# A change to a kernel

A Trainium2 kernel in raw Bass. Each change is traced through the code before it is run; then its result is given, and at the end why.

## The inputs

From the reference program:

~~~python
D_MODEL = 1024
BATCH = 1
SEQ = 128
DEPTH = 2
DEC_BATCH = 1
DEC_SEQ = 256
PAST_LEN = 128
GRID_W = 64
HEAD_DIM = 64
NA_HEADS = 4
NA_WIN_H = 8
NA_WIN_W = 16
MLA_HEADS = 6
MLA_Q_RANK = 256
MLA_KV_RANK = 128
MLA_NOPE_DIM = 64
MLA_ROPE_DIM = 32
MLA_V_DIM = 64
MLA_QK_DIM = MLA_NOPE_DIM + MLA_ROPE_DIM
SWA_HEADS = 6
SWA_KV_HEADS = 2
SWA_WINDOW = 128
ROPE_BASE = 10000.0
Q_BLOCK = 128
N_EXPERTS = 16
N_EXPERT_GROUPS = 4
EXPERTS_PER_GROUP = N_EXPERTS // N_EXPERT_GROUPS
TOP_K = 2
D_EXPERT = 512
RMS_EPS = 1e-6
N_MOD = 6
NA_IN = 3 * NA_HEADS * HEAD_DIM
MLA_IN = MLA_Q_RANK + MLA_KV_RANK + MLA_ROPE_DIM
SWA_IN = (SWA_HEADS + 2 * SWA_KV_HEADS) * HEAD_DIM
IN_WIDTH = NA_IN + MLA_IN + SWA_IN
MIX_WIDTH = NA_HEADS * HEAD_DIM + MLA_HEADS * MLA_V_DIM + SWA_HEADS * HEAD_DIM
kernel_name = "hybrid_prefix_flow_trunk_step"
~~~

The reference program's inputs, by name, type and shape:

~~~text
x_prompt: float32 [1, 128, 1024]
x_sample: float32 [1, 256, 1024]
c: float32 [1, 1024]
cache_na_k: float32 [1, 2, 128, 4, 64]
cache_na_v: float32 [1, 2, 128, 4, 64]
cache_mla_ckv: float32 [1, 2, 128, 128]
cache_mla_kpe: float32 [1, 2, 128, 32]
cache_swa_k: float32 [1, 2, 128, 2, 64]
cache_swa_v: float32 [1, 2, 128, 2, 64]
c_ctx: float32 [1024]
w_ada: float32 [2, 1024, 6144]
b_ada: float32 [2, 6144]
g_attn: float32 [2, 1024]
w_in: float32 [2, 1024, 1824]
g_mla_q: float32 [2, 256]
w_mla_qb: float32 [2, 256, 576]
g_mla_kv: float32 [2, 128]
w_mla_kvb: float32 [2, 128, 768]
na_rpb: float32 [2, 4, 15, 31]
swa_sink: float32 [2, 6]
w_out: float32 [2, 1024, 1024]
g_ffn: float32 [2, 1024]
w_router: float32 [1024, 16]
b_router: float32 [16]
w_gate: float32 [2, 16, 1024, 512]
w_up: float32 [2, 16, 1024, 512]
w_down: float32 [2, 16, 512, 1024]
g_final: float32 [1024]
~~~

## The kernel

This version passes the check below. Parts that the changes do not touch are left out, as marked.

~~~python
from contextlib import ExitStack
import numpy as np
import concourse.bass as bass
from concourse import mybir
F32 = mybir.dt.float32
F32R = mybir.dt.float32r
BF16 = mybir.dt.bfloat16
I32 = mybir.dt.int32
ALU = mybir.AluOpType
ACT = mybir.ActivationFunctionType
AX = mybir.AxisListType
P = 128
# ... lines 13 to 28 left out
NE, NG, EPG, TOPK = 16, 4, 4, 2
# ... lines 30 to 37 left out
BIG = 2048.0
TW = 2 * GW
DRS = 2 * GR - 1
SLOTS = 6
CW = 4096
N_ADA, N_IN, N_OUT = 12, 4, 2
PASSES = NT
MOE_CH = 3 * NE
# ... lines 46 to 58 left out
LAYER_AT = [0, MOE_AT[0] + MOE_CH]
assert all((a + b) % SLOTS == 0 for a, b in zip(MOE_AT, LAYER_AT)) and LAYER_AT[1] % SLOTS == 0
# ... lines 61 to 70 left out
def constants():
# ... lines 72 to 111 left out
    put("before", np.tile((e[None, :] < e[:, None]).astype(np.float32).reshape(1, 16), (P, 1)))
    put("tokid", i[:, None] + P * np.arange(NT)[None, :] - BIG)
# ... lines 114 to 117 left out
def ada_in_step(i):
    if i % 2 or i // 2 > len(ADA_ATT):
        return []
    k = i // 2
    return [f"A{x}{c}" for x, c in ADA_ATT[k:k + 1]] + ([f"B{x}{c}" for x, c in ADA_ATT[k - 1:k]] if k else [])
# ... lines 123 to 125 left out
def job_order():
    order = ["vecA", "vecB"] + [f"x{t}{h}" for t in range(NT) for h in range(2)]
    for l in range(DEPTH):
# ... lines 129 to 132 left out
        for i in range(NS + LAG_PV):
            if i < NS:
                n.append(f"S{i}")
            n += ENTRY.get(i, [])
            if l == 0:
                n += ada_in_step(i)
            if 0 <= i - LAG_T < NS:
# ... lines 140 to 156 left out
        before = {busy[k] for k in taken if busy[k] is not None}
# ... lines 158 to 164 left out
STEPS = [(pair, t) for pair in PAIR_ORDER for t in range(NT)]
NS = len(STEPS)
# ... lines 167 to 182 left out
def build(nc, A, C_dram, O):
    with ExitStack() as ctx:
        def sb(name, shape, dt=F32):
            return ctx.enter_context(nc.sbuf_tensor(name, shape, dt))
        def both(name, shape):
            with ExitStack() as first:
                plain = first.enter_context(nc.sbuf_tensor(name, shape, F32))
            return plain, sb(name + "_r", shape, F32R)
        def sem(name):
            return ctx.enter_context(nc.semaphore(name))
        ring, ring_r = zip(*(both(f"ring{i}", [P, CW]) for i in range(SLOTS)))
        cst = sb("cst", [P, KEPT_W])
        zT = sb("zT", [P, KT, T])
        hT = sb("hT", [P, KT, T])
        vT = sb("vT", [P, 2, P])
        modT = sb("modT", [P, DEPTH, 48, 2])
        gain = sb("gain", [P, 2, KT, 2])
        sil = sb("sil", [P, 3, 16])
        sil32 = sb("sil32", [P, KT, 32])
        arow = sb("arow", [P, 512])
        identb = sb("identb", [P, P], BF16)
        swab = sb("swab", [P, 2 * TS], BF16)
        sinks = sb("sinks", [P, DEPTH, SH])
        ns = sb("ns", [P, 6, NT])
        st = sb("st", [P, 4, 6, 2])
        nsink = sb("nsink", [P, DEPTH, 3, 2])
        wr = sb("wr", [P, KT, NE])
# ... lines 210 to 217 stand in the diff
        wkvb = sb("wkvb", [P, MH * (ND + VD)])
        WORK = 16384
        work, work_r = both("work", [P, WORK])
        at = [0]
        def carve(n, base=None, src=work):
            if base is not None:
                at[0] = base
            a = at[0]
            at[0] += n
            assert at[0] <= WORK, at[0]
            return src[:, a:a + n]
        def c3(v, a):
            return v.rearrange("p (a b) -> p a b", a=a)
        xrows = c3(carve(NT * D, 0), NT)
        vecs = c3(carve(2 * P), 2)
        swaf = carve(2 * TS)
        qna = c3(carve(2 * T, 0), 2)
        kna = c3(carve(2 * TK), 2)
        vna = c3(carve(4 * NAH * HD), 4)
        kpeT = carve(TK)
        mq = c3(carve(MH * T), MH)
        mk_at = at[0]
        mk = c3(carve(MH * TK), MH)
        mv = c3(carve(4 * MH * VD), 4)
        swq = c3(carve(3 * T), 3)
        swk = carve(TK)
# ... lines 244 to 339 left out
        s_oneh = sem("s_oneh")
        s_slotp = sem("s_slotp")
        s_slot = sem("s_slot")
        s_gcol = sem("s_gcol")
        s_rest = sem("s_rest")
        s_g = [sem(f"s_g{i}") for i in range(2)]
        s_xt = sem("s_xt")
        s_xh = sem("s_xh")
        s_xs = sem("s_xs")
        s_hi = sem("s_hi")
        s_lo = sem("s_lo")
        s_hu = sem("s_hu")
        s_gd = sem("s_gd")
        s_gu = sem("s_gu")
        s_sg = sem("s_sg")
        s_a = sem("s_a")
        s_at = sem("s_at")
        s_ah = sem("s_ah")
        s_as = sem("s_as")
        s_y = sem("s_y")
        s_ys = sem("s_ys")
# ... lines 361 to 364 left out
        s_gf = {(l, p): [sem(f"s_g_{l}{p}{i}") for i in range(2)] for l in range(DEPTH) for p in range(1, PASSES)}
        s_scf = {(l, p): [sem(f"s_sc_{l}{p}{i}") for i in range(2)] for l in range(DEPTH) for p in range(1, PASSES)}
        s_further = sem("s_further")
        s_land = [sem(f"s_land{i}") for i in range(SLOTS)]
        s_land2 = [sem(f"s_landf{i}") for i in range(SLOTS)]
        s_fill = [sem(f"s_fill{b}") for b in range(NB)]
        s_evac = [sem(f"s_evac{b}") for b in range(NB)]
        def wait(eng, s, v):
            if isinstance(v, int) and v <= 0:
                return
            eng.wait_ge(s, v)
# ... lines 376 to 399 left out
                self.n += 1
                ins.then_inc(self.s, 1)
                self.eng.wait_ge(self.s, self.n)
        def landed(l, k):
            slot, n = k % SLOTS, LAYER_AT[l] + k
            more = sum(parts - 1 for l2 in range(l + 1) for name, parts in PARTS.items()
                       for at_ in [STREAM[l2].index(name)] if at_ % SLOTS == slot and LAYER_AT[l2] + at_ <= n)
            return slot, 16 * (n // SLOTS + 1 + more)
        def arrived(eng, l, name):
            slot, v = landed(l, STREAM[l].index(name))
            eng.wait_ge(s_land[slot], v)
            return ring[slot][:]
        def sel(cond):
            return slice(TP, T) if cond == 0 else slice(0, TP)
        def further_passes(eng, most, run, skip, p=1):
            with eng.If(most > P * p):
                run(p)
                if p + 1 < PASSES:
                    further_passes(eng, most, run, skip, p + 1)
            with eng.Else():
                skip(p, PASSES - p)
        block = ctx.enter_context(nc.Block())
        def place(e_half, kind):
            pos = 3 * (1 + e_half) - 1 + kind
            return pos % SLOTS, pos // SLOTS
        def moe_land(l, p, slot, use):
# ... lines 426 to 432 stand in the diff
            if isinstance(e, int) and e in (0, NE):
                return first + (kind if e == 0 else MOE_CH - 1)
            return 3 * e - 1 + kind + first
        def gathers(l, p):
            return (s_g, [l * k for k in G_PASS]) if p == 0 else (s_gf[l, p], [0, 0])
        def scatters(l, p):
            return (s_sc, l * SC_PASS) if p == 0 else (s_scf[l, p], 0)
        def last_reader(l, k):
            kind, *x = STREAM[l][k]
            if kind == "ada":
                return (l, f"A{x[0]}{x[1]}")
            return (l, {"in": ("nak1", "nav2", "swv2", "swq2"), "out": ("op3", "op7")}[kind][x[0]])
        def ring_after_experts(sp, slot, n):
            s, back = ((s_gu, 1), (s_y, 2), (s_gd, 0), (s_gu, 0), (s_y, 1), (s_y, 0))[slot]
            sp.wait_ge(s, n * NE - back)
        wg_d = A["w_gate"].rearrange("l e (p k) n -> l e p (k n)", p=P)
        wu_d = A["w_up"].rearrange("l e (p k) n -> l e p (k n)", p=P)
        wd_d = A["w_down"].rearrange("l e (p k) n -> l e p (k n)", p=P)
        @block.sync
        def _(sp):
            sp.dma_start(cst[:], C_dram[:, 0:KEPT_W]).then_inc(s_const, 16)
            row = 0
            for name, n in (("b_ada", DEPTH * 48), ("g_attn", DEPTH * KT), ("g_ffn", DEPTH * KT)):
                sp.dma_start(vecs[row:row + n, 0, :], A[name].rearrange("l (j p) -> (l j) p", p=P)).then_inc(s_vec, 16)
                row += n
            sp.dma_start(vecs[0:8, 1, :], A["c"].rearrange("o (j p) -> (o j) p", p=P)).then_inc(s_vec, 16)
# ... lines 459 to 465 left out
            def chunk(l, k, parts):
                slot = k % SLOTS
                if k >= SLOTS:
                    is_filled(sp, last_reader(l, k - SLOTS))
                elif l > 0:
                    if k == 4:
                        sp.wait_ge(s_yl[NT - 1], 16 * l)
                    ring_after_experts(sp, slot, PASSES * (l - 1) + 1)
# ... lines 474 to 506 left out
            for l in range(DEPTH):
# ... lines 508 to 518 left out
                def stream(p):
                    n = PASSES * l + p
                    def before(slot):
                        if p == 0:
                            is_filled(sp, last_reader(l, MOE_AT[l] - SLOTS + slot))
# ... lines 524 to 529 left out
                    def step(i, u):
                        e = 2 * i + 1 + u
                        for kind, (w, s, back) in enumerate(((wg_d, s_gd, 1), (wu_d, s_gu, 1), (wd_d, s_y, 2))):
                            slot, use = place(u, kind)
                            if isinstance(i, int) and i == 0 and use == 0:
                                before(slot)
                            elif isinstance(i, int) and i == 0:
                                sp.wait_ge((s_gd, s_gu)[slot], n * NE + 1)
                            else:
                                sp.wait_ge(s, e + n * NE - back)
                            load(l, p, slot, use, w, e - (kind == 2))
                    step(0, 0)
                    step(0, 1)
                    with sp.Fori(1, NE // 2 - 1) as i:
                        step(i, 0)
                        step(i, 1)
                    step(NE // 2 - 1, 0)
                    sp.wait_ge(s_gd, n * NE + NE - 1)
# ... lines 548 to 553 left out
                def skip_streams(p, many):
                    for s in s_land2:
                        wait(sp, s, 16 * (MOE_CH // SLOTS) * ((PASSES - 1) * l + p - 1))
                        for _ in range(many):
                            sp.sem_inc(s, 16 * MOE_CH // SLOTS)
# ... lines 559 to 568 left out
        def _(pe):
# ... lines 570 to 615 left out
            for l in range(DEPTH):
# ... lines 617 to 750 left out
                def turn(i):
                    fill_begin((l, f"T{i}"))
                    b = two_banks((l, f"T{i}"), 512)
                    for s in range(2):
                        pe.wait_ge(s_nrm, 2 * (l * NS + i) + s + 1)
# ... lines 756 to 758 left out
                def values(i):
# ... lines 760 to 764 left out
                    if t == 0:
                        wait(pe, s_o, l * 8 + i // 3 - 1)
# ... lines 767 to 774 left out
                for i in range(NS + LAG_PV):
                    if i < NS:
                        scores(i)
                    entry(i)
                    for j in ada_in_step(i) if l == 0 else []:
                        ada(j)
                    if 0 <= i - LAG_T < NS:
# ... lines 782 to 813 left out
                for j in route[3:5]:
                    ada(j)
                pe.wait_ge(s_mask, l + 1)
                m = rw[:, 4, :].rearrange("p (t e) -> p t e", t=NT)
                b = fill_begin((l, "rank"))
                for t in range(NT):
                    for t2 in range(t):
                        mm(b[:, t * NE:(t + 1) * NE], ones, m[:, t2, :], start=(t2 == 0), stop=False)
                    last = mm(b[:, t * NE:(t + 1) * NE], cv("tri"), m[:, t, :], start=(t == 0), stop=True)
                filled((l, "rank"), last)
                for t in range(NT):
                    last = mm(banks[7][:, 0:NE], ones, m[:, t, :], start=(t == 0), stop=(t == NT - 1))
                last.then_inc(s_counted, 1)
                for j in route[5:]:
                    ada(j)
                for bk in range(NB):
                    pe.wait_ge(s_evac[bk], sum(JOB[j][0] == bk for j in LIST[:LIST.index((l, "y00") if l else (1, BETWEEN[0]))]))
                def experts(p):
                    n = PASSES * l + p
                    for q in range(NG):
                        pe.wait_ge(s_oneh, n * NG + q + 1)
                        for t in range(NT):
                            for e in range(EPG):
                                c = e * 4
                                last = mm(bS[q][:, c:c + 4], onehot[:, q % 2, t, e, :], vals[:, t, q * EPG + e, :],
                                          start=(t == 0 and e == 0), stop=(t == NT - 1), skip_group_check=True)
# ... lines 840 to 846 stand in the diff
                    def product(outs, x_hi, x_lo, slot, m, done):
                        nk = CW // 512 // len(outs)
                        hi, lo = (w.rearrange("p (k b n) -> p k b n", k=nk, n=512) for w in (w_hi[:, slot % 2, :], ring_r[slot][:]))
                        pe.wait_ge(s_hi, m + 1)
                        for half, b in enumerate(outs):
                            for k in range(nk):
                                mm(b[:], x_hi[:, k, :], hi[:, k, half, :], start=(k == 0), stop=False)
                                last = mm(b[:], x_lo[:, k, :], hi[:, k, half, :], start=False, stop=False)
                        last.then_inc(s_hu, 1)
                        pe.wait_ge(s_lo, m + 1)
                        for half, b in enumerate(outs):
                            for k in range(nk):
# ... lines 859 to 865 stand in the diff
                    def down(e, slot):
                        pe.wait_ge(s_as, n * NE + e + 1)
                        wait(pe, s_ys, n * NE + e)
                        product(bY, aT_hi, aT_lo, slot, chunk_no(l, p, e + 1, 2), s_y)
                    def turn_a(e):
                        pe.wait_ge(s_a, n * NE + e + 1)
                        for k in range(4):
                            last = turn_(bA[:, k * P:(k + 1) * P], sa[:, k::4], ident)
                        last.then_inc(s_at, 1)
                    g0, g1 = gathers(l, p)[1]
                    tokens(0, 0, g0 + 16)
                    pe.wait_ge(s_slot, NG * n + 3)
                    gate_up(0, (0, 1))
# ... lines 879 to 888 stand in the diff
                    step(0, 1)
# ... lines 890 to 908 stand in the diff
                        pe.wait_ge(s_ys, done * NE)
                    ada(j, 1)
                pe.wait_ge(s_ys, done * NE)
                for t in range(NT):
                    pe.wait_ge(s_ysum, l * NT + t + 1)
                    for h in range(2):
                        turn4((l, f"y{t}{h}"), lambda k: yl[:, t, 0, (4 * h + k) * P:(4 * h + k + 1) * P])
                    if t:
                        for h in range(2):
                            piece_sums(l + 1, t - 1, h)
                    for j in BETWEEN_ROWS if (l, t) == (0, 0) else []:
                        ada(j, 1)
                for h in range(2):
                    piece_sums(l + 1, NT - 1, h)
                for j in BETWEEN_SUMS if l == 0 else []:
                    ada(j, 1)
            spread("nfb", roots_before(DEPTH, 0) + 1)
            for h in range(2):
                if h == 0:
                    pe.wait_ge(s_hv, 4 * norm_no(DEPTH, 0) + 1)
                else:
                    read_out(pe, "nfb")
                for t in range(NT):
                    turn4(f"fo{t}{h}", lambda k: hT[:, 4 * h + k, t * P:(t + 1) * P])
        @block.scalar
        def _(act):
# ... lines 935 to 972 left out
            for l in range(DEPTH):
# ... lines 974 to 1023 left out
                def exps(i):
                    pair, t = STEPS[i]
                    n = P if t == 0 else T
                    r = i % 4
                    if i >= 3:
                        is_filled(act, (l, f"T{i - 3}"))
                    if i == 0:
                        is_filled(act, (l, "mq5"))
                    if i == 1:
                        act.wait_ge(s_qkv, 3 * (l + 1))
                        is_filled(act, (l, "rows1"))
                    if i == 2:
                        act.wait_ge(s_kpr, l + 1)
                        is_filled(act, (l, "rows2"))
                    act.wait_ge(s_max, l * NS + i + 1)
                    take(act, (l, f"S{i}"))
                    b = two_banks((l, f"S{i}"), n)
                    for s in range(2):
                        ins = A_(pr[(2 * i + s) % 6][:, 0:n], b[:, s], ACT.Exp, bias=st[:, r, 0, s:s + 1],
                                 accum_out=st[:, r, 1, s:s + 1])
                    evac((l, f"S{i}"), ins)
                    if pair >= 5:
                        A_(st[:, r, 3, :], st[:, r, 2, :], ACT.Exp).then_inc(s_snk, 1)
                def turned(i):
                    n = P if STEPS[i][1] == 0 else T
                    if i >= 2:
                        act.wait_ge(s_pv, l * NS + i - 1)
                    take(act, (l, f"T{i}"))
# ... lines 1052 to 1062 stand in the diff
                    ada_row(l, j)
                modulate(l, 1)
                if l + 1 < DEPTH:
                    act.wait_ge(s_bmw, 16 * (l + 2))
                copy((l, "router"), rlog, T)
                read_out(act, (l, "routerT"))
                A_(rw[:, 0, :], rw[:, 0, :], ACT.Exp, scale=-1.0).then_inc(s_rexp, 1)
                for t in range(NT):
                    copy((l, f"hr{t}0"), hrow[t][:, 0:512], 512)
                    copy((l, f"hr{t}1"), hrow[t][:, 512:1024], 512)
                    read_out(act, (l, f"hr{t}1"))
                    act.dma_start(hscr[t * P:(t + 1) * P, :], hrow[t]).then_inc(s_hscr, 16)
                for j in route[3:]:
                    ada_row(l, j)
                def experts(p):
                    n = PASSES * l + p
                    def upper(e, kind, slot, i=0, use=0):
                        m = chunk_no(l, p, e, kind)
                        s, v = moe_land(l, p, slot, use)
                        act.wait_ge(s, v + 16 * i)
                        if not (isinstance(e, int) and e == 0):
                            act.wait_ge(s_hu, m - 1)
# ... lines 1085 to 1091 stand in the diff
                    def silu(e):
                        act.wait_ge(s_gd, n * NE + e + 1)
                        wait(act, s_at, n * NE + e)
                        A_(sa, bG[:], ACT.Silu).then_inc(s_sg, 1)
                    def turned_upper(e):
                        act.wait_ge(s_at, n * NE + e + 1)
                        wait(act, s_y, n * NE + e)
                        A_(aT_hi, bA[:].rearrange("p (k s) -> p k s", k=4), ACT.Copy).then_inc(s_ah, 1)
                    def rows_out(e, par, stored):
                        act.wait_ge(s_y, n * NE + e + 1)
                        wait(act, scatters(l, p)[0][par], stored)
                        A_(ysb[:, par, 0:512], bY[0][:], ACT.Copy)
                        A_(ysb[:, par, 512:1024], bY[1][:], ACT.Copy).then_inc(s_ys, 1)
                    wait(act, s_y, n * NE)
                    upper(0, 0, 0)
                    upper(0, 1, 1)
                    tokens_upper(0)
                    upper(1, 0, place(0, 0)[0], 0, place(0, 0)[1])
                    silu(0)
                    tokens_upper(1)
                    upper(1, 1, place(0, 1)[0], 0, place(0, 1)[1])
                    turned_upper(0)
                    def step(i, u, last=False):
                        e = 2 * i + 1 + u
                        slot, use = place(u, 2)
                        upper(e, 2, slot, i, use)
                        silu(e)
# ... lines 1119 to 1128 stand in the diff
                    step(0, 1)
                    with act.Fori(1, NE // 2 - 1) as i:
# ... lines 1131 to 1144 stand in the diff
                act.wait_ge(s_sc[1], (l + 1) * SC_PASS)
                act.wait_ge(s_further, (PASSES - 1) * (l + 1))
                for t in range(NT):
                    act.dma_start(yl[:, t], yscr.rearrange("(k t p) d -> t p k d", k=TOPK, p=P)[t]).then_inc(s_yl[t], 16)
                for j in BETWEEN_LAST + BETWEEN_ROWS if l == 0 else []:
                    ada_row(1, j)
            piece_squares(lambda t, h: (DEPTH - 1, f"y{t}{h}"))
            for t in range(NT):
                copy(f"fo{t}0", xrows[:, t, 0:512], 512)
        @block.vector
        def _(v):
            tt, ts, stt, tc = (nc.vector.tensor_tensor, nc.vector.tensor_scalar, nc.vector.scalar_tensor_tensor,
                               nc.vector.tensor_copy)
            chain = Chain(v, s_chainv)
            v.wait_ge(s_const, 16)
            tc(identb[:], ident)
            v.wait_ge(s_swaf, 16)
            tc(swab[:], swaf)
            for name, i, n in (("vecA", 0, P), ("vecB", 1, 30)):
                b = take(v, name)
                evac(name, tc(vT[:, i, 0:n], b[:, 0:n]))
            read_out(v, "vecB")
            tc(sil[:, 0, :], vT[:, 1, 0:16]).then_inc(s_silx, 1)
            v.wait_ge(s_silx, 2)
            chain(ts(sil[:, 2, :], sil[:, 1, :], 1.0, None, ALU.add))
            chain(nc.vector.reciprocal(sil[:, 1, :], sil[:, 2, :]))
# ... lines 1171 to 1178 left out
            def rsqrt(j, nfeat):
# ... lines 1180 to 1191 left out
                chain(ts(ns[:, 4, :].bitcast(I32), x.bitcast(I32), 1, None, ALU.logical_shift_right))
                ts(xh, x, -0.5, None, ALU.mult)
                chain(ts(y.bitcast(I32), ns[:, 4, :].bitcast(I32), -1.0, 1597463007.0, ALU.mult, ALU.add))
# ... lines 1195 to 1242 left out
            for l in range(DEPTH):
# ... lines 1244 to 1336 left out
                def out(nth):
# ... lines 1338 to 1340 left out
                    v.wait_ge(s_pv, l * NS + 3 * (nth + 1))
                    tc(hT[:, pair, :], bO[nth % 2][:, 0:T]).then_inc(s_o, 1)
                for i in range(NS + LAG_PV + 1):
                    if i < NS:
                        top(i)
                    if 1 <= i <= NS:
                        norm(i - 1)
                    for j in ada_in_step(i) if l == 0 else []:
# ... lines 1349 to 1397 left out
                beaten(R[3], R[5], NT * NG)
                chain(ts(R[5], R[5], TOPK - 0.5, None, ALU.is_lt))
                chain(tt(R[6], R[3], R[5], ALU.mult))
                chain(nc.vector.tensor_reduce(R[7][:, 0:NT * NG], g4(R[6]), AX.X, ALU.add))
                beaten(R[7][:, 0:NT * NG], R[8][:, 0:NT * NG], NT)
                chain(ts(R[8][:, 0:NT * NG], R[8][:, 0:NT * NG], 0.5, None, ALU.is_lt))
                tt(g4(R[4]), g4(R[5]), R[8][:, 0:NT * NG].unsqueeze(2).to_broadcast([P, NT * NG, EPG]), ALU.mult)\
# ... lines 1405 to 1414 left out
                chain(tt(cmp1, spread4(R[4], "i"), before.unsqueeze(1).to_broadcast([P, NT * NG, EPG, EPG]), ALU.mult))
# ... lines 1416 to 1425 left out
                def experts(p):
                    n = PASSES * l + p
                    if p:
                        ts(rank, rank, -float(P), None, ALU.add).then_inc(s_rest, 1)
                        v.wait_ge(s_rest, (PASSES - 1) * l + p)
                        v.wait_ge(s_y, n * NE)
                        for k in range(2):
                            v.wait_ge(gathers(l, p - 1)[0][k], gathers(l, p - 1)[1][k] + G_PASS[k])
                            v.wait_ge(scatters(l, p - 1)[0][k], scatters(l, p - 1)[1] + SC_PASS)
                    rk = te(rank)
                    def slots(q):
                        v.wait_ge(s_slotp, NG * n + q + 1)
                        sl = bS[q][:, 0:4 * EPG].rearrange("p (e c) -> p e c", c=4)
                        c = slice(EPG * q, EPG * (q + 1))
                        ts(idxg[:, c], sl[:, :, 0], BIG, None, ALU.add)
                        ts(idxs[:, c], sl[:, :, 1], BIG, None, ALU.add)
                        nc.vector.tensor_reduce(gsl[:, c], sl[:, :, 2:4], AX.X, ALU.add).then_inc(s_slot, 1)
                    for q in range(NG):
                        if q >= 2:
                            slots(q - 2)
                        for t in range(NT):
                            ins = tt(onehot[:, q % 2, t], cv("iota").unsqueeze(1).to_broadcast([P, EPG, P]),
                                     rk[:, t, q * EPG:(q + 1) * EPG].unsqueeze(2).to_broadcast([P, EPG, P]), ALU.is_equal)
                        ins.then_inc(s_oneh, 1)
                    slots(NG - 2)
                    def rest(e, kind, slot):
                        m = chunk_no(l, p, e, kind)
# ... lines 1453 to 1459 stand in the diff
                        ins.then_inc(s_xs, 1)
                    def activate(e, par):
                        tc(gcol[:, par:par + 1], gsl[:, e:e + 1] if isinstance(e, int) else gsl[:, bass.ds(e, 1)]).then_inc(s_gcol, 1)
                        v.wait_ge(s_gcol, n * NE + e + 1)
                        v.wait_ge(s_gu, n * NE + e + 1)
                        v.wait_ge(s_sg, n * NE + e + 1)
                        stt(sa, bU[:], gcol[:, par:par + 1], sa, ALU.mult, ALU.mult).then_inc(s_a, 1)
                    def turned_rest(e):
                        v.wait_ge(s_ah, n * NE + e + 1)
                        tt(aT_lo, bA[:].rearrange("p (k s) -> p k s", k=4), aT_hi.bitcast(F32), ALU.subtract).then_inc(s_as, 1)
                    rest(0, 0, 0)
                    slots(NG - 1)
                    tokens_rest(0)
                    if p == 0:
                        v.wait_ge(s_counted, l + 1)
                        chain(nc.vector.tensor_reduce(cnt[:, 0:1], banks[7][:, 0:NE], AX.X, ALU.max))
                        tc(cnti[:, 0:1], cnt[:, 0:1]).then_inc(s_cnt, 1)
                    v.wait_ge(s_slot, NG * (n + 1))
                    rest(0, 1, 1)
                    activate(0, 0)
                    tokens_rest(1)
                    rest(1, 0, place(0, 0)[0])
                    turned_rest(0)
                    rest(1, 1, place(0, 1)[0])
                    def step(i, u, last=False):
# ... lines 1485 to 1493 stand in the diff
                    step(0, 0)
                    step(0, 1)
                    with v.Fori(1, NE // 2 - 1) as i:
# ... lines 1497 to 1509 stand in the diff
                def add_rows(t):
                    v.wait_ge(s_yl[t], 16 * (l + 1))
                    tt(yl[:, t, 0, :], yl[:, t, 0, :], yl[:, t, 1, :], ALU.add).then_inc(s_ysum, 1)
                for j in BETWEEN_LAST if l == 0 else []:
                    ada(1, j)
                add_rows(0)
                for t in range(NT):
                    cond = 1 if t == 0 else 0
                    for h in range(2):
                        if h and t + 1 < NT:
                            add_rows(t + 1)
                            for j in BETWEEN_ROWS if (l, t) == (0, 0) else []:
                                ada(1, j)
                        b = take(v, (l, f"y{t}{h}"))
                        for k in range(4):
                            x = zT[:, 4 * h + k, t * P:(t + 1) * P]
                            ins = stt(x, b[:, k * P:(k + 1) * P], modT[:, l, 40 + 4 * h + k, cond:cond + 1], x, ALU.mult, ALU.add)
                        evac((l, f"y{t}{h}"), ins)
                read_out(v, (l, "y21"))
            rsqrt((DEPTH, 0), D)
            normalise_last("nfb")
            for t in range(NT):
                b = take(v, f"fo{t}1")
                evac(f"fo{t}1", tc(xrows[:, t, 512:1024], b[:]))
        @block.gpsimd
        def _(g):
# ... lines 1536 to 1542 stand in the diff
            g.dma_start(brt[:], A["b_router"].rearrange("(o e) -> o e", o=1).to_broadcast([P, NE])).then_inc(s_bs, 16)
            g.dma_start(wr[:], A["w_router"].rearrange("(k p) e -> p k e", p=P)).then_inc(s_bs, 16)
            for i in range(DEPTH * NAH):
                g.dma_start(bpad[DRS * i:DRS * (i + 1), GW - NWW:GW + NWW - 1],
                            A["na_rpb"][i // NAH, i % NAH, NWH - GR:NWH + GR - 1, :]).then_inc(s_bp, 16)
            g.wait_ge(s_bp, 16 * DEPTH * NAH)
            def masked_bias(l):
                for qr in range(GR):
                    for h in range(NAH):
                        src = bass.AP(bscr.tensor, ((l * NAH + h) * DRS + GR - 1 - qr) * GW * TW + GW - 1,
                                      [[TW - 1, GW], [GW * TW, GR], [1, GW]])
                        dst = bm_made[GW * (qr % 2):GW * (qr % 2 + 1), NAH * (qr // 2) + h, :]
                        g.dma_start(dst.rearrange("p (r c) -> p r c", r=GR), src).then_inc(s_bmd, 16)
                g.wait_ge(s_bmd, 16 * GR * NAH * (l + 1))
                b3 = bm_made.rearrange("p h (r c) -> p (h r) c", c=GW)
                nc.gpsimd.tensor_tensor(b3, b3, cv("colmask").unsqueeze(1).to_broadcast([P, 2 * NAH * GR, GW]), ALU.add)\
                    .then_inc(s_masked, 1)
                g.wait_ge(s_masked, l + 1)
                g.dma_start(bmscr[:, l, :], bm_made.rearrange("p h n -> p (h n)")).then_inc(s_bmw, 16)
                g.wait_ge(s_bmw, 16 * (l + 1))
            for l in range(DEPTH):
                is_filled(g, (0, "cq0") if l == 0 else (l - 1, "y21"))
                if l == 0:
                    read_out(g, "vecB")
                chain(nc.gpsimd.memset(ckp[:, 0:ND], 0.0))
                for dst, src in ((cnk, A["cache_na_k"][0, l].rearrange("t h d -> t (h d)")), (cck, A["cache_mla_ckv"][0, l]),
# ... lines 1569 to 1573 left out
                g.dma_start(wkvb[:], A["w_mla_kvb"][l]).then_inc(s_lat, 16)
                if l == 0:
                    nrow = DEPTH * NAH * DRS
                    g.dma_start(bscr.rearrange("r (q c) -> r q c", q=GW), bpad[0:nrow, :].unsqueeze(1).to_broadcast([nrow, GW, TW]))\
                        .then_inc(s_bscr, 16)
                    g.wait_ge(s_bscr, 16)
                    masked_bias(0)
                read_out(g, (l, "cache2"))
                g.dma_start(bm.rearrange("p h n -> p (h n)"), bmscr[:, l, :]).then_inc(s_bm, 16)
                g.wait_ge(s_kr, l + 1)
                nc.gpsimd.tensor_copy(mk[ND:QKD, :, :], kpeT[ND:QKD, :].unsqueeze(1).to_broadcast([RD, MH, TK])).then_inc(s_kpr, 1)
                read_out(g, (l, "rows2"))
                for name, src in (("new_na_k", rows_o[:, 0:2 * P]), ("new_mla_ckv", rows_o[:, 2 * P:3 * P]),
                                  ("new_swa_k", rows_o[:, 3 * P:4 * P]), ("new_mla_kpe", rows_o[:, 4 * P:4 * P + RD]),
                                  ("new_na_v", vna[:, 0, :]), ("new_swa_v", swv[:, 0, :])):
                    dst = O[name][0, l]
                    if len(dst.shape) == 3:
                        dst = dst.rearrange("t h d -> t (h d)")
                    g.dma_start(dst, src).then_inc(s_store, 16)
                g.wait_ge(s_bs, 16 * 4)
                g.wait_ge(s_o, 8 * (l + 1))
                nc.gpsimd.memset(wr32[:, :, NE:32], 0.0).then_inc(s_wr, 1)
                nc.gpsimd.tensor_copy(wr32[:, :, 0:NE], wr[:]).then_inc(s_wr, 1)
                if l + 1 < DEPTH:
                    masked_bias(l + 1)
                g.wait_ge(s_hscr, 16 * NT * (l + 1))
# ... lines 1600 to 1608 stand in the diff
                        if e < 2:
                            continue
                        g.wait_ge(s_ys, n * NE + e - 1)
                        g.indirect_dma_start(yscr, bass.IndirectOffsetOnAxis(ap=idxs[:, e - 2:e - 1], axis=0), ysb[:, e % 2, :], None,
                                             bounds_check=bound_y, oob_is_err=False).then_inc(scatters(l, p)[0][e % 2], 16)
                experts(0)
                g.wait_ge(s_cnt, l + 1)
                most = g.value_load(cnti[0:1, 0:1], min_val=0, max_val=T)
                def experts_and_scatters(p):
                    experts(p)
                    for k in range(2):
                        g.wait_ge(gathers(l, p)[0][k], G_PASS[k])
                        g.wait_ge(scatters(l, p)[0][k], SC_PASS)
                    g.sem_inc(s_further, 1)
                further_passes(g, most, experts_and_scatters, lambda p, many: g.sem_inc(s_further, many))
INS = ["x_prompt", "x_sample", "c", "cache_na_k", "cache_na_v", "cache_mla_ckv", "cache_mla_kpe", "cache_swa_k",
       "cache_swa_v", "c_ctx", "w_ada", "b_ada", "g_attn", "w_in", "g_mla_q", "w_mla_qb", "g_mla_kv", "w_mla_kvb", "na_rpb",
       "swa_sink", "w_out", "g_ffn", "w_router", "b_router", "w_gate", "w_up", "w_down", "g_final"]
OUTS = [("y_prompt", (1, TP, D)), ("y_sample", (1, TS, D)), ("new_na_k", (1, DEPTH, TP, NAH, HD)),
        ("new_na_v", (1, DEPTH, TP, NAH, HD)), ("new_mla_ckv", (1, DEPTH, TP, KR)), ("new_mla_kpe", (1, DEPTH, TP, RD)),
        ("new_swa_k", (1, DEPTH, TP, SKV, HD)), ("new_swa_v", (1, DEPTH, TP, SKV, HD))]
def kernel(**inputs):
    import numpy as _np
    import concourse.bacc as _bacc
    from concourse import mybir as _mybir
    from concourse.bass_utils import run_bass_kernel_spmd as _run
# ... lines 1635 to 1646 left out
~~~

## The check

Each version is built for the chip and then run in the instruction-level simulator with its race detector on. The run must end, and the outputs must be finite and agree with the reference within bounds. A version can fail by a data race, a semaphore race, a deadlock, NaN or inf, wrong values, a read of memory that it has not written, or a refusal by the build. The simulator fills memory that was never written with NaN and refuses most reads of bytes that still belong to an earlier tile.

## Change 1, to the kernel above

~~~diff
--- before.py
+++ after.py
@@ -210,8 +210,8 @@
         brt = sb("brt", [P, NE])
         cnt = sb("cnt", [P, 4])
         cnti = sb("cnti", [P, 2], I32)
-        idxg = sb("idxg", [P, NE + 1], I32)
-        idxs = sb("idxs", [P, NE + 1], I32)
+        idxg = sb("idxg", [P, NE], I32)
+        idxs = sb("idxs", [P, NE], I32)
         gsl = sb("gsl", [P, NE])
         gcol = sb("gcol", [P, 2])
         wqb = sb("wqb", [P, 2, MH * QKD])
@@ -426,7 +426,7 @@
             if p == 0:
                 return s_land[slot], landed(l, MOE_AT[l] + SLOTS * use + slot)[1]
             return s_land2[slot], 16 * ((MOE_CH // SLOTS) * ((PASSES - 1) * l + p - 1) + use + 1)
-        G_PASS = (16 * (NE // 2 + 1), 16 * (NE // 2))
+        G_PASS = (16 * (NE // 2), 16 * (NE // 2))
         SC_PASS = 16 * (NE // 2)
         def chunk_no(l, p, e, kind):
             first = MOE_CH * (PASSES * l + p)
@@ -840,7 +840,7 @@
                         last.then_inc(s_slotp, 1)
                     def tokens(e, par, land):
                         pe.wait_ge(gathers(l, p)[0][par], land)
-                        wait(pe, s_xs, n * (NE + 1) + e)
+                        wait(pe, s_xs, n * NE + e)
                         for k in range(KT):
                             last = turn_(bX[k // 4][:, (k % 4) * P:(k % 4 + 1) * P], grow[:, par, k::KT], ident)
                         last.then_inc(s_xt, 1)
@@ -859,7 +859,7 @@
                                 last = mm(b[:], x_hi[:, k, :], lo[:, k, half, :], start=False, stop=(k == nk - 1))
                         last.then_inc(done, 1)
                     def gate_up(e, slots):
-                        pe.wait_ge(s_xs, n * (NE + 1) + e + 1)
+                        pe.wait_ge(s_xs, n * NE + e + 1)
                         wait(pe, s_a, n * NE + e)
                         product([bG], xs_hi, xs_lo, slots[0], chunk_no(l, p, e, 0), s_gd)
                         product([bU], xs_hi, xs_lo, slots[1], chunk_no(l, p, e, 1), s_gu)
@@ -879,10 +879,11 @@
                     tokens(1, 1, g1 + 16)
                     pe.wait_ge(s_slot, NG * (n + 1))
                     turn_a(0)
-                    def step(i, u):
+                    def step(i, u, last=False):
                         e = 2 * i + 1 + u
                         gate_up(e, [place(u, kind)[0] for kind in range(2)])
-                        tokens(e + 1, u, (g0 if u == 0 else g1) + 16 * i + 32)
+                        if not last:
+                            tokens(e + 1, u, (g0 if u == 0 else g1) + 16 * i + 32)
                         down(e - 1, place(u, 2)[0])
                         turn_a(e)
                     step(0, 0)
@@ -890,19 +891,19 @@
                     with pe.Fori(1, NE // 2 - 1) as i:
                         step(i, 0)
                         step(i, 1)
-                    step(NE // 2 - 1, 0)
+                    step(NE // 2 - 1, 0, last=True)
                     down(NE - 1, SLOTS - 1)
                 experts(0)
                 pe.wait_ge(s_cnt, l + 1)
                 most = pe.value_load(cnti[0:1, 0:1], min_val=0, max_val=T)
                 def skip_experts(p, many):
                     pe.wait_ge(s_y, NE * (PASSES * l + p))
-                    for s, k in ((s_slotp, NG), (s_xt, NE + 1), (s_hu, MOE_CH), (s_gd, NE), (s_gu, NE), (s_at, NE),
+                    for s, k in ((s_slotp, NG), (s_xt, NE), (s_hu, MOE_CH), (s_gd, NE), (s_gu, NE), (s_at, NE),
                                  (s_y, NE)):
                         pe.sem_inc(s, many * k)
                 further_passes(pe, most, experts, skip_experts)
                 done = PASSES * (l + 1)
-                pe.wait_ge(s_xs, done * (NE + 1))
+                pe.wait_ge(s_xs, done * NE)
                 pe.wait_ge(s_as, done * NE)
                 for j in BETWEEN_LAST if l == 0 else []:
                     if JOB[1, j][0] == 5:
@@ -1052,11 +1053,14 @@
                     evac((l, f"T{i}"), A_(pt[i % 2][:, :, 0:n], two_banks((l, f"T{i}"), n), ACT.Copy))
                 for i in range(NS + LAG_T):
                     entry(i)
-                    for j in ada_in_step(i) if l == 0 else []:
+                    pieces = ada_in_step(i) if l == 0 else []
+                    if pieces and i < NS:
+                        exps(i)
+                    for j in pieces:
                         ada_row(l, j)
                     if i >= LAG_T:
                         turned(i - LAG_T)
-                    if i < NS:
+                    if i < NS and not pieces:
                         exps(i)
                 squares_behind_out(l)
                 for j in route[0:3]:
@@ -1085,7 +1089,7 @@
                             act.wait_ge(s_lo, m - 1)
                         A_(w_hi[:, slot % 2, :], ring[slot][:], ACT.Copy).then_inc(s_hi, 1)
                     def tokens_upper(e):
-                        act.wait_ge(s_xt, n * (NE + 1) + e + 1)
+                        act.wait_ge(s_xt, n * NE + e + 1)
                         wait(act, s_gu, n * NE + e)
                         A_(xs_hi[:, 0:4, :], bX[0][:].rearrange("p (k s) -> p k s", k=4), ACT.Copy)
                         A_(xs_hi[:, 4:8, :], bX[1][:].rearrange("p (k s) -> p k s", k=4), ACT.Copy).then_inc(s_xh, 1)
@@ -1119,10 +1123,11 @@
                         if not last:
                             slot, use = place(1 - u, 0)
                             upper(e + 1, 0, slot, i + u, use)
-                        tokens_upper(e + 1)
-                        if not last:
+                            tokens_upper(e + 1)
                             slot, use = place(1 - u, 1)
                             upper(e + 1, 1, slot, i + u, use)
+                        else:
+                            upper(NE, 2, SLOTS - 1, 0, NE // 2 - 1)
                         rows_out(e - 1, u, scatters(l, p)[1] + 16 * i)
                         turned_upper(e)
                     step(0, 0)
@@ -1131,14 +1136,13 @@
                         step(i, 0)
                         step(i, 1)
                     step(NE // 2 - 1, 0, last=True)
-                    upper(NE, 2, SLOTS - 1, 0, NE // 2 - 1)
                     rows_out(NE - 1, 1, scatters(l, p)[1] + SC_PASS - 16)
                 experts(0)
                 act.wait_ge(s_cnt, l + 1)
                 most = act.value_load(cnti[0:1, 0:1], min_val=0, max_val=T)
                 def skip_experts(p, many):
                     act.wait_ge(s_ys, NE * (PASSES * l + p))
-                    for s, k in ((s_xh, NE + 1), (s_hi, MOE_CH), (s_sg, NE), (s_ah, NE), (s_ys, NE)):
+                    for s, k in ((s_xh, NE), (s_hi, MOE_CH), (s_sg, NE), (s_ah, NE), (s_ys, NE)):
                         act.sem_inc(s, many * k)
                 further_passes(act, most, experts, skip_experts)
                 act.wait_ge(s_sc[0], (l + 1) * SC_PASS)
@@ -1453,7 +1457,7 @@
                         v.wait_ge(s_hi, m + 1)
                         tt(ring_r[slot][:], ring[slot][:], w_hi[:, slot % 2, :].bitcast(F32), ALU.subtract).then_inc(s_lo, 1)
                     def tokens_rest(e):
-                        v.wait_ge(s_xh, n * (NE + 1) + e + 1)
+                        v.wait_ge(s_xh, n * NE + e + 1)
                         for h in range(2):
                             ins = tt(xs_lo[:, 4 * h:4 * h + 4, :], bX[h][:].rearrange("p (k s) -> p k s", k=4),
                                      xs_hi[:, 4 * h:4 * h + 4, :].bitcast(F32), ALU.subtract)
@@ -1485,9 +1489,11 @@
                         e = 2 * i + 1 + u
                         rest(e, 2, place(u, 2)[0])
                         activate(e, 1 - u)
-                        tokens_rest(e + 1)
                         if not last:
+                            tokens_rest(e + 1)
                             rest(e + 1, 0, place(1 - u, 0)[0])
+                        else:
+                            rest(NE, 2, SLOTS - 1)
                         turned_rest(e)
                         if not last:
                             rest(e + 1, 1, place(1 - u, 1)[0])
@@ -1497,13 +1503,13 @@
                         step(i, 0)
                         step(i, 1)
                     step(NE // 2 - 1, 0, last=True)
-                    rest(NE, 2, SLOTS - 1)
                 experts(0)
                 v.wait_ge(s_cnt, l + 1)
                 most = v.value_load(cnti[0:1, 0:1], min_val=0, max_val=T)
                 def skip_experts(p, many):
                     v.wait_ge(s_lo, MOE_CH * (PASSES * l + p))
-                    for s, k in ((s_rest, 1), (s_oneh, NG), (s_slot, NG), (s_gcol, NE), (s_xs, NE + 1), (s_lo, MOE_CH),
+                    v.wait_ge(s_as, NE * (PASSES * l + p))
+                    for s, k in ((s_rest, 1), (s_oneh, NG), (s_slot, NG), (s_gcol, NE), (s_xs, NE), (s_lo, MOE_CH),
                                  (s_a, NE), (s_as, NE)):
                         v.sem_inc(s, many * k)
                 further_passes(v, most, experts, skip_experts)
@@ -1536,7 +1542,6 @@
             g.dma_start(swaf, C_dram[:, KEPT_W:CONST_W]).then_inc(s_swaf, 16)
             bound_h, bound_y = g.to_reg(T - 1), g.to_reg(TOPK * T - 1)
             chain = Chain(g, s_chainp)
-            nc.gpsimd.memset(idxg[:, NE:NE + 1], int(BIG))
             chain(nc.gpsimd.memset(bpad, 0.0))
             for l in range(DEPTH):
                 g.dma_start(sinks[:, l, :], A["swa_sink"][l:l + 1, :].to_broadcast([P, SH])).then_inc(s_bs, 16)
@@ -1600,9 +1605,9 @@
                 def experts(p):
                     n = PASSES * l + p
                     for e in range(-2, NE + 2):
-                        if e + 2 <= NE:
+                        if e + 2 < NE:
                             g.wait_ge(s_slot, NG * n + min((e + 2) // EPG, NG - 1) + 1)
-                            wait(g, s_xt, n * (NE + 1) + max(e + 1, 0))
+                            wait(g, s_xt, n * NE + max(e + 1, 0))
                             g.indirect_dma_start(grow[:, e % 2, :], None, hscr,
                                                  bass.IndirectOffsetOnAxis(ap=idxg[:, e + 2:e + 3], axis=0),
                                                  bounds_check=bound_h, oob_is_err=False).then_inc(gathers(l, p)[0][e % 2], 16)
~~~

### Trace

1. The hunks in order.
- `idxg`, `idxs` lose column NE.
- `G_PASS` goes from (144, 128) to (128, 128).
- PE `tokens`, `gate_up`: `s_xs` base is now `n * NE`.
- PE `step` gains `last`, which skips `tokens(16)`; the skip amount of `s_xt` and the final `s_xs` wait use NE.
- ACT attention loop: on steps with ada pieces, `exps(i)` moves ahead of `ada_row` and `turned`.
- ACT experts: `s_xt` base NE; `tokens_upper(16)` goes; `upper(NE, 2, 5, 0, 7)` moves ahead of `rows_out(14)` and `turned_upper(15)`; skip of `s_xh` is NE.
- DVE: `s_xh` base NE; `tokens_rest(16)` goes; `rest(NE, 2, 5)` moves ahead of `turned_rest(15)`; skip gains a wait on `s_as`, and `s_xs` counts NE.
- GpSimd: the memset of `idxg[:, 16]` goes; gathers run for `e + 2 < NE`, with the `s_xt` base at NE.

2. Gather counts. For e = -2 … 13 the gathers are 0 … 15: eight on parity 0, eight on parity 1, each +16, so 128 and 128. This equals `G_PASS`. PE waits: `tokens(0, 0, g0 + 16)` and `tokens(1, 1, g1 + 16)`; `step(0,0)` asks token 2 on parity 0 for 32; `step(3,1)` asks token 9 on parity 1 for 80, its fifth gather; `step(6,1)` asks token 15 for 128. `step(7,0,last=True)` asks nothing. For l = 1, `l * k` = 128, so token 0 asks 144. Each wait sees a unique completion, because the next gather on that parity waits for `s_xt` of the token that consumed the last one.

3. Does `grow` get overwritten early? Gather e+2 waits `s_xt >= n*16 + max(e+1, 0)`. At e = 0 that is 1, token 0 turned; at e = 13 it is 14, token 13 turned, parity 1. At the start of pass 1 both first gathers wait for 16, the whole of pass 0. The `idxg` reuse in a later pass is held by DVE's wait on `gathers(l, p - 1)[1][k] + G_PASS[k]`, now 128 per side and reachable. Across layers, PE has observed every gather before the rest follows.

4. bX, `xs_hi` and `xs_lo`. `tokens(e)` waits `s_xs >= 16n + e`, so DVE has finished with bX and `xs_hi` of e-1. `tokens_upper(e)` waits `s_gu >= 16n + e`, so the gate/up products of e-1 are done with `xs_hi`; `tokens_rest(e)` inherits that through `s_xh`. At e = 15, `gate_up` wants `s_xs` 16, supplied by `tokens_rest(15)` in `step(6,1)`. After the passes PE waits `done * NE`, which is 16 per pass. Is bX still read then? No: `s_xs` 16 follows both readers.

5. Does the moved `upper(16)` cycle? Its chunk is first+47, slot 5, `w_hi` half 1. It waits `s_hu >= 46` and `s_lo >= 46` (first taken as 0): chunks 0 to 45 through their hi products and remainders. Chunk 45 is up of expert 15, whose `upper` and `rest` both ran in the step before. PE's `gate_up(15)` needs `s_xs` 16, `s_a` 15, `s_hi`/`s_lo` 46: all earlier. So `s_hu` reaches 46 without any later ACT work. The load of chunk 47 is behind `s_gd` 15, gate of expert 14, also earlier. Half 1 was last used by chunk 45, so overwriting it is covered by exactly these two waits.

6. The rest of the last step by hand. ACT: `upper(15,2)`, `silu(15)` (needs `s_gd` 16, `s_at` 15), `upper(16)`, `rows_out(14)`, `turned_upper(15)`, `rows_out(15)`. DVE: `rest(15,2)`, `activate(15)`, `rest(16)` (`s_hi` 48), `turned_rest(15)`. PE: `gate_up(15)`, `down(14)` (`s_as` 15, `s_ys` 14, `s_lo` 47), `turn_a(15)` (`s_a` 16), `down(15)` (`s_as` 16, `s_ys` 15, `s_lo` 48). `rest(16)` hangs only on ACT's `upper(16)`; `down(14)` gives `s_y` 15 to `rows_out(14)`; `turn_a(15)` gives `s_at` 16 to `turned_upper(15)`. `rows_out(14)` wants 112 on scatter parity 0, seven scatters (0 … 12), whose `s_ys` is earlier. No loop. `rest(16)` writes `ring_r[5]`, last read for chunk 41, finished long before.

7. Skips. On DVE the last engine increment is now `s_as`, no longer `s_lo`. Could `sem_inc` on `s_as` race an unfinished `turned_rest(15)`? The new `v.wait_ge(s_as, NE * (PASSES * l + p))` closes it; the Trainium skill says the VectorE queue is strict FIFO, so `s_xs`, `s_a` and the rest precede. ACT's last remains `rows_out(15)`, waited by `s_ys`; PE's last remains `down(15)`, waited by `s_y`. Skipped amounts NE for `s_xt`, `s_xh`, `s_xs` equal what a run pass adds, so n = 3 at l = 1 starts from 48.

8. The next pass after the shorter tail. ACT begins with `wait(act, s_y, n * NE)`, so `w_hi` is free; DVE with p > 0 also waits `s_y`. PE waits `s_as` and later `s_ys` before between-layer jobs; `s_as` 16 implies bU, bG and bA were read. The dropped memset had only the dummy column as its reader; indices 0 to 15 are written by `slots`. The following `bpad` memset has its own chain wait.

9. Attention reorder. At even i with pieces, `exps(i)` waits T{i-3}, `s_max` of step i, S{i}, and at i = 0 also mq5, at i = 2 also rows2 and `s_kpr`. PE issues S{i}, then entry(i), ada, T{i-LAG_T}. DVE issues `top(i)` before its `ada` of step i, so `s_max` does not wait for this step's ada. For i ≥ 1, S{i} needs banks whose owners ACT releases earlier. Is T{i-3} behind this step's ada on PE? `LAG_T` is on a left-out line. At 2 or less T{i-3} is already issued in a previous step and the order is harmless; at 3 it would come after ada, and a cycle would also need T to take a bank that `ada_row` of this step frees. The bank allocation is left out too. The buffers `pr[(2 * i + s) % 6]` still keep their T{i-3} guard, and `arow` is untouched by `exps`; `ada_row` keeps its order relative to itself and carries its own waits, which are unseen.

10. Per-bank evacuation counts. `s_evac[b]` sums in the order of `LIST`, and a bank's next fill waits for the previous evacuation, so a changed ACT order across banks cannot swap increments within one bank. The `exps` and `turned` pairs stay on distinct steps.

11. Weighing. Every 17-to-16 count on the printed lines agrees: gathers, `s_xt`, `s_xh`, `s_xs`, skip amounts and the final wait. The riskiest new access is `upper(16)` writing `w_hi` half 1 early, closed by `act.wait_ge(s_hu, m - 1)` and `act.wait_ge(s_lo, m - 1)`. The residual doubt is a cycle from `exps(i)` ahead of `ada_row`, resting on unseen lines. The forecast is a pass.

Verdict before the run: it passes the check (chance of passing: 86 in 100).

### Result

The version passed the check. It also gave the right result on a Trainium2 chip.

## Why change 1 passed

A near version failed with a semaphore race:

~~~text
SemaphoreRace: PE (I-2534) waits for semaphore $165 s_as >= 16, which can be met by DVE (I-10097) (incremented it to 16) and also by DVE (I-10490) (incremented it to 48): on hardware the wait may pass after either.
~~~

From that version to this one:

~~~diff
--- before.py
+++ after.py
@@ -1509,4 +1509,5 @@
                 def skip_experts(p, many):
                     v.wait_ge(s_lo, MOE_CH * (PASSES * l + p))
+                    v.wait_ge(s_as, NE * (PASSES * l + p))
                     for s, k in ((s_rest, 1), (s_oneh, NG), (s_slot, NG), (s_gcol, NE), (s_xs, NE), (s_lo, MOE_CH),
                                  (s_a, NE), (s_as, NE)):
~~~

The fragile place is the DVE tail. The change runs `rest(NE, 2, SLOTS - 1)`, which raises `s_lo` to 48, before `turned_rest(e)`, whose completion raises `s_as` to 16. Previously `rest` came last, so `v.wait_ge(s_lo, MOE_CH * (PASSES * l + p))` in `skip_experts` also covered `s_as`. After the reorder it does not: `sem_inc` on `s_as` could come while the last `turned_rest` was unfinished. `v.wait_ge(s_as, NE * (PASSES * l + p))` closes this; for l = 0, p = 1 it asks for 16.

The near version lacks only that line. Its message fits: I-10097 takes `s_as` to 16, likely `turned_rest(15)`; I-10490 takes it to 48, the skip of two passes, 2 × 16. PE's I-2534 is likely `pe.wait_ge(s_as, n * NE + e + 1)` in `down(15)` of pass 0. An early skip would give 15 + 32 = 47 and let `down(15)` read `aT_lo` before `turned_rest(15)` has finished writing it.

The deciding rule is the message's: on hardware the wait may pass after either increment, because the skip's is ordered neither after the wait nor after the increment to 16. The Trainium skill's PSUM page supports it: sequencer-only instructions wait only for dispatch of earlier engine work, not completion. The near version on a chip: not run.

The trace in hindsight. The forecast was right. Step 7 decided it: it saw that DVE's last increment is now `s_as` and named the line that closes the race. Step 11 ranks the early `upper(16)` write as riskiest, though the near run's fault lay at step 7's place; step 5's two waits do cover that write, with 46 chunks counted. Recounts agree: eight gathers per parity (128), seven scatters (112), `s_lo` 47 and 48, start from 48 for l = 1. Step 9 rested on the left-out `LAG_T` and bank allocation, and step 10 on the unseen fill rule. The pass settles step 9's doubt about a cycle from `exps(i)` ahead of `ada_row`: none on this build, and the chip run also ended with the right result.

To carry over. When an engine's last semaphore-raising instructions are reordered, check each skip path that bulk-increments those semaphores: its wait must cover the instruction that is now last, unless the bulk increment is already ordered after that instruction's increment or after the waits that count it.
